# A change to a kernel

A Trainium2 kernel in Tile. Each change is traced through the code before it is run; then its result is given, and at the end why.

## The inputs

From the reference program:

~~~python
D_MODEL = 1024
BATCH = 1
SEQ = 1024
DEPTH = 1
PLE_DIM = 256
MIX_WIDTH = D_MODEL
POOL_WIDTH = MIX_WIDTH // 2
POOL_WINDOWS = (2, 4, 8, 16)
N_POOL_GROUPS = len(POOL_WINDOWS)
POOL_GROUP = POOL_WIDTH // N_POOL_GROUPS
HEAD_DIM = 64
ATTN_WIDTH = MIX_WIDTH - POOL_WIDTH
N_Q_HEADS = ATTN_WIDTH // HEAD_DIM
N_KV_HEADS = 2
GQA_GROUP = N_Q_HEADS // N_KV_HEADS
KV_WIDTH = N_KV_HEADS * HEAD_DIM
IN_WIDTH = POOL_WIDTH + ATTN_WIDTH + 2 * KV_WIDTH
WINDOW = 128
BLOCK = 128
D_FF = 4 * D_MODEL
LN_EPS = 1e-5
DEEPNORM_ALPHA = (2 * DEPTH) ** 0.25
DEEPNORM_BETA = (8 * DEPTH) ** -0.25
NEG_INF = -1e30
kernel_name = "hymba_pool_swa_deepnorm_layer"
_drawn_inputs = setup_inputs
def setup_inputs(seed: int = 0) -> dict:
    key = jax.random.key(seed)
    ks = jax.random.split(key, 16)
    f32 = jnp.float32
    def nrm(k, shape, std):
        return jax.random.normal(k, shape, f32) * std
    return {
        "x": nrm(ks[0], (BATCH, SEQ, D_MODEL), 1.0),
        "p": nrm(ks[1], (DEPTH, BATCH, SEQ, PLE_DIM), 1.0),
        "w_in": nrm(ks[2], (DEPTH, D_MODEL, IN_WIDTH), D_MODEL ** -0.5),
        "w_pool": nrm(ks[3], (DEPTH, N_POOL_GROUPS, POOL_GROUP, POOL_GROUP), POOL_GROUP ** -0.5),
        "pool_scale": 1.0 + nrm(ks[4], (DEPTH, POOL_WIDTH), 0.1),
        "attn_sinks": nrm(ks[5], (DEPTH, N_Q_HEADS), 0.5),
        "w_out": nrm(ks[6], (DEPTH, MIX_WIDTH, D_MODEL), MIX_WIDTH ** -0.5 * DEEPNORM_BETA),
        "ln1_g": 1.0 + nrm(ks[7], (DEPTH, D_MODEL), 0.05),
        "ln1_b": nrm(ks[8], (DEPTH, D_MODEL), 0.02),
        "w_ff1": nrm(ks[9], (DEPTH, D_MODEL, D_FF), D_MODEL ** -0.5),
        "w_ff2": nrm(ks[10], (DEPTH, D_FF, D_MODEL), D_FF ** -0.5 * DEEPNORM_BETA),
        "ln2_g": 1.0 + nrm(ks[11], (DEPTH, D_MODEL), 0.05),
        "ln2_b": nrm(ks[12], (DEPTH, D_MODEL), 0.02),
        "w_ple": nrm(ks[13], (DEPTH, PLE_DIM, D_MODEL), PLE_DIM ** -0.5),
        "w_ple_gate": nrm(ks[14], (DEPTH, D_MODEL, D_MODEL), D_MODEL ** -0.5),
        "b_ple_gate": nrm(ks[15], (DEPTH, D_MODEL), 0.02),
    }
def setup_inputs(seed=0):
    import zlib
    import numpy as np
    out = dict(_drawn_inputs(seed))
    spreads = {}
    factors = {'attn_sinks': 8.0, 'ln1_b': 3.163, 'ln2_b': 3.22, 'b_ple_gate': 8.0}
    for name, (base, spread) in spreads.items():
        noise = np.random.default_rng([zlib.crc32(name.encode()), seed]).standard_normal(out[name].shape)
        drawn = base * np.exp(spread * noise) if base else spread * noise
        out[name] = __import__('jax').numpy.asarray(drawn.astype(out[name].dtype))
    for name, factor in factors.items():
        out[name] = (out[name] * factor).astype(out[name].dtype)
    return out
~~~

## The kernel

This version passes the check below.

~~~python
import math
from contextlib import ExitStack
import concourse.bass as bass
import concourse.tile as tile
from concourse import mybir
from concourse.masks import make_identity
from concourse._compat import with_exitstack
F32 = mybir.dt.float32
F32R = mybir.dt.float32r
AF = mybir.ActivationFunctionType
ALU = mybir.AluOpType
P = 128
D = 1024
S = 1024
HALF = 512
NT = S // P
NK = D // P
DFF = 4096
NF = DFF // P
FG = 4
PLE = 256
NH = 8
HD = 64
LN_EPS = 1e-5
ALPHA = 2.0 ** 0.25
WINDOWS = (2, 4, 8, 16)
PAD = 16
SLOPES = [2.0 ** -(h + 1) for h in range(NH)]
@with_exitstack
def layer(ctx, tc, xT, x, pT, w_in, w_pool, pscale, sinks, w_out, ln1, w1, w2, ln2, w_ple, w_gate, bgate, bias, rcount, out):
    nc = tc.nc
    cp = ctx.enter_context(tc.tile_pool(name="cp", bufs=1))
    sb = ctx.enter_context(tc.tile_pool(name="sb", bufs=1))
    ps = ctx.enter_context(tc.tile_pool(name="ps", bufs=1, space=bass.MemoryType.PSUM))
    uid = [0]
    def nm(s):
        uid[0] += 1
        return f"{s}_{uid[0]}"
    def big(shape, dt=F32R):
        return sb.tile(shape, dt, tag="c", bufs=6, name=nm("c"))
    def wt(shape, dt=F32R):
        return sb.tile(shape, dt, tag="w", bufs=7, name=nm("w"))
    def nat(shape, dt=F32):
        return sb.tile(shape, dt, tag="n", bufs=8, name=nm("n"))
    def stage(shape):
        return sb.tile(shape, F32, tag="st", bufs=2, name=nm("st"))
    def tmp(shape, dt=F32):
        return sb.tile(shape, dt, tag="tmp", bufs=5, name=nm("tmp"))
    def small(shape):
        return sb.tile(shape, F32, tag="sm", bufs=12, name=nm("sm"))
    def acc_ps():
        return ps.tile([P, HALF], F32, tag="mm", bufs=3, name=nm("mm"))
    def tr_ps():
        return ps.tile([P, 4, P], F32, tag="pt", bufs=2, name=nm("pt"))
    def high(dst, src, scale=None):
        if scale is None:
            nc.scalar.copy(out=dst, in_=src)
        else:
            nc.scalar.mul(out=dst, in_=src, mul=scale)
    def low(eng, dst, src, hi):
        eng.tensor_tensor(out=dst, in0=src, in1=hi.bitcast(F32), op=ALU.subtract)
    def load_split(dst_h, dst_l, src, shape, eng, st=None):
        st = stage(shape) if st is None else st
        nc.sync.dma_start(out=st, in_=src)
        high(dst_h, st)
        low(eng, dst_l, st, dst_h)
    def mm3(o, ah, al, bh, bl, first, last):
        nc.tensor.matmul(o, ah, bh, start=first, stop=False)
        nc.tensor.matmul(o, ah, bl, start=False, stop=False)
        nc.tensor.matmul(o, al, bh, start=False, stop=last)
    ident = cp.tile([P, P], F32, name="ident")
    make_identity(nc, ident)
    mhalf = cp.tile([P, 1], F32, name="mhalf")
    nc.vector.memset(mhalf, -0.5)
    xs = [[big([P, 2, 4, HALF]) for _ in range(2)] for _ in range(2)]
    def load_x(t):
        for kp in range(4):
            d = xs[t][kp // 2][:, :, (kp % 2) * 2 : (kp % 2) * 2 + 2, :]
            load_split(d[:, 0], d[:, 1], xT[t, kp], None, nc.vector, nat([P, 2, HALF]))
    def load_win(c, eng):
        w = wt([P, 2, NK, P])
        load_split(w[:, 0], w[:, 1], w_in[c], [P, NK, P], eng)
        return w
    def z_tile(w, t):
        o = acc_ps()
        for k in range(NK):
            xk = xs[t][k // 4]
            mm3(o, w[:, 0, k, :], w[:, 1, k, :], xk[:, 0, k % 4, :], xk[:, 1, k % 4, :], k == 0, k == NK - 1)
        return o
    wK = load_win(0, nc.vector)
    load_x(0)
    load_x(1)
    sink_sb = cp.tile([P, NH], F32, name="sink_sb")
    nc.sync.dma_start(out=sink_sb, in_=sinks.partition_broadcast(P))
    psc = cp.tile([P, 4], F32, name="psc")
    nc.sync.dma_start(out=psc, in_=pscale)
    rc = cp.tile([P, PAD], F32, name="rc")
    nc.sync.dma_start(out=rc, in_=rcount.partition_broadcast(P))
    KH = [wt([P, 2, 2, HALF]) for _ in range(2)]
    for t in range(2):
        o = z_tile(wK, t)
        for g in range(2):
            r = slice(g * HD, (g + 1) * HD)
            high(KH[t][0:HD, 0, g, :], o[r, :])
            high(KH[t][HD:P, 0, g, :], o[r, :])
            low(nc.vector, KH[t][0:HD, 1, g, :], o[r, :], KH[t][0:HD, 0, g, :])
            low(nc.vector, KH[t][HD:P, 1, g, :], o[r, :], KH[t][HD:P, 0, g, :])
    VV = wt([P, NT, 2, 2, HD])
    wV = load_win(1, nc.gpsimd)
    for t in range(2):
        o = z_tile(wV, t)
        vt = tmp([P, HALF])
        nc.scalar.copy(out=vt, in_=o)
        pv = tr_ps()
        for b in range(4):
            nc.tensor.transpose(pv[:, b, :], vt[:, b * P : (b + 1) * P], ident)
        v4 = pv.rearrange("p b (g d) -> p b g d", g=2)
        dst = VV[:, 4 * t : 4 * t + 4]
        for g in range(2):
            high(dst[:, :, g, 0, :], v4[:, :, g, :])
            low(nc.vector, dst[:, :, g, 1, :], v4[:, :, g, :], dst[:, :, g, 0, :])
    QQ = [[None] * 4 for _ in range(2)]
    for j in range(4):
        w = load_win(2 + j, nc.gpsimd)
        for t in range(2):
            o = z_tile(w, t)
            q = nat([P, 2, HALF], F32R)
            QQ[t][j] = q
            for i in range(2):
                r = slice(i * HD, (i + 1) * HD)
                sc = HD ** -0.5 / SLOPES[2 * j + i]
                high(q[0:HD, i, :], o[r, :], sc)
                nc.vector.scalar_tensor_tensor(
                    out=q[HD:P, i, :], in0=o[r, :], scalar=sc, in1=q[0:HD, i, :].bitcast(F32),
                    op0=ALU.mult, op1=ALU.subtract,
                )
    nd = cp.tile([P, 2 * P], F32, name="nd")
    nc.sync.dma_start(out=nd, in_=bias)
    mixA = [big([P, 2, 4, HALF]) for _ in range(2)]
    def attention(n):
        t, c = n // 4, (n % 4) * P
        yt = tmp([P, 4, P])
        lo = 0 if n else 1
        for g in range(2):
            s = ps.tile([P, 4, 2 * P], F32, tag="s", bufs=1, name=nm("s"))
            for i in range(4):
                h = 4 * g + i
                ql = QQ[t][h // 2][:, h % 2, c : c + P]
                if n % 4:
                    parts = [(slice(0, 2 * P), KH[t], c - P, 2 * P)]
                elif n:
                    parts = [(slice(0, P), KH[t - 1], HALF - P, P), (slice(P, 2 * P), KH[t], c, P)]
                else:
                    parts = [(slice(P, 2 * P), KH[t], c, P)]
                for dst, kt, k0, kn in parts:
                    nc.tensor.matmul(s[:, i, dst], ql, kt[:, 0, g, k0 : k0 + kn], start=True, stop=False)
                    nc.tensor.matmul(s[:, i, dst], ql, kt[:, 1, g, k0 : k0 + kn], start=False, stop=True)
            e = tmp([P, 4, 2 * P + 4])
            k0 = lo * P
            st = small([P, 12])
            for i in range(4):
                h = 4 * g + i
                nc.vector.tensor_tensor_reduce(
                    out=e[:, i, k0 : 2 * P], in0=s[:, i, k0 : 2 * P], in1=nd[:, k0 : 2 * P],
                    scale=SLOPES[h], scalar=sink_sb[:, h : h + 1], op0=ALU.add, op1=ALU.max, accum_out=st[:, i : i + 1],
                )
            nc.gpsimd.tensor_copy(out=e[:, :, 2 * P], in_=sink_sb[:, 4 * g : 4 * g + 4])
            nc.vector.tensor_scalar(out=st[:, 4:8], in0=st[:, 0:4], scalar1=-1.0, scalar2=None, op0=ALU.mult)
            den = small([P, 8])
            for i in range(4):
                nc.scalar.activation(
                    out=e[:, i, k0 : 2 * P + 1], in_=e[:, i, k0 : 2 * P + 1], func=AF.Exp,
                    bias=st[:, 4 + i : 5 + i], scale=1.0, accum_out=den[:, i : i + 1],
                )
            nc.vector.reciprocal(out=den[:, 4:8], in_=den[:, 0:4])
            for i in range(4):
                nc.vector.tensor_scalar(
                    out=e[:, i, k0 : 2 * P], in0=e[:, i, k0 : 2 * P], scalar1=den[:, 4 + i : 5 + i], scalar2=None, op0=ALU.mult
                )
            av = ps.tile([P, HALF], F32, tag="av", bufs=1, name=nm("av"))
            for kb in range(lo, 2):
                pt = tr_ps()
                for i in range(4):
                    nc.tensor.transpose(pt[:, i, :], e[:, i, kb * P : (kb + 1) * P], ident)
                pp = tmp([P, 2, 4, P], F32R)
                high(pp[:, 0], pt)
                low(nc.vector, pp[:, 1], pt, pp[:, 0])
                blk = n - 1 + kb
                nc.tensor.matmul(av, VV[:, blk, g], pp[:, 0], start=(kb == lo), stop=False)
                nc.tensor.matmul(av, VV[:, blk, g], pp[:, 1], start=False, stop=(kb == 1))
            yl = tmp([HD, HALF])
            nc.scalar.copy(out=yl, in_=av[HD:P, :])
            nc.vector.tensor_tensor(
                out=yt[g * HD : (g + 1) * HD].rearrange("p a b -> p (a b)"), in0=av[0:HD, :], in1=yl, op=ALU.add
            )
        m = mixA[t]
        high(m[:, 0, :, c : c + P], yt)
        low(nc.gpsimd, m[:, 1, :, c : c + P], yt, m[:, 0, :, c : c + P])
    mixP = [big([P, 2, 4, HALF]) for _ in range(2)]
    wp = cp.tile([P, 2, 4, P], F32R, name="wp")
    halo = cp.tile([P, 4, PAD], F32, name="halo")
    nc.gpsimd.memset(halo, 0.0)
    wP = [None] * 4
    def pooling(gi, t):
        win = WINDOWS[gi]
        o = z_tile(wP[gi], t)
        u = tmp([P, PAD + HALF])
        nc.gpsimd.tensor_copy(out=u[:, 0:PAD], in_=halo[:, gi, :])
        nc.scalar.copy(out=u[:, PAD:], in_=o)
        if t == 0:
            nc.gpsimd.tensor_copy(out=halo[:, gi, :], in_=u[:, HALF : HALF + PAD])
        sums = tmp([P, 2, PAD + HALF])
        cur, a, side = 1, u, 0
        while cur < win:
            d0 = 2 * cur - 1
            b = sums[:, side, :]
            nc.gpsimd.tensor_tensor(out=b[:, d0:], in0=a[:, d0:], in1=a[:, d0 - cur : PAD + HALF - cur], op=ALU.add)
            a, side, cur = b, 1 - side, 2 * cur
        dd = sums[:, side, PAD:]
        nc.vector.scalar_tensor_tensor(
            out=dd, in0=a[:, PAD:], scalar=1.0 / win, in1=u[:, PAD:], op0=ALU.mult, op1=ALU.subtract
        )
        if t == 0:
            f = win - 1
            nc.gpsimd.tensor_tensor(out=dd[:, 0:f], in0=a[:, PAD : PAD + f], in1=rc[:, 0:f], op=ALU.mult)
            nc.gpsimd.tensor_tensor(out=dd[:, 0:f], in0=dd[:, 0:f], in1=u[:, PAD : PAD + f], op=ALU.subtract)
        dT = tmp([P, 2, HALF], F32R)
        high(dT[:, 0], dd)
        low(nc.gpsimd, dT[:, 1], dd, dT[:, 0])
        y = acc_ps()
        mm3(y, wp[:, 0, gi, :], wp[:, 1, gi, :], dT[:, 0], dT[:, 1], True, True)
        m = mixP[t]
        high(m[:, 0, gi, :], y, psc[:, gi : gi + 1])
        nc.vector.scalar_tensor_tensor(
            out=m[:, 1, gi, :], in0=y, scalar=psc[:, gi : gi + 1], in1=m[:, 0, gi, :].bitcast(F32),
            op0=ALU.mult, op1=ALU.subtract,
        )
    for n in range(4):
        attention(n)
    load_split(wp[:, 0], wp[:, 1], w_pool, [P, 4, P], nc.gpsimd)
    for gi in (3, 2, 1, 0):
        wP[gi] = load_win(6 + gi, nc.gpsimd)
        pooling(gi, 0)
    for n in range(4, NT):
        attention(n)
    for gi in (3, 2, 1, 0):
        pooling(gi, 1)
    hn = [None] * NT
    hT = [[None] * 2 for _ in range(2)]
    g1 = None
    def layer_norm(y, gb):
        st = small([P, 2, 6])
        for i in range(2):
            nc.vector.bn_stats(out=st[:, i, :], in_=y[:, i * HALF : (i + 1) * HALF])
        mv = small([P, 8])
        nc.vector.bn_aggr(out=mv[:, 0:2], in_=st.rearrange("p a b -> p (a b)"))
        v, r0, e, r = mv[:, 2:3], mv[:, 3:4], mv[:, 4:5], mv[:, 5:6]
        nc.vector.tensor_scalar(out=v, in0=mv[:, 1:2], scalar1=LN_EPS, scalar2=None, op0=ALU.add)
        nc.gpsimd.tensor_tensor(out=r0, in0=v, in1=mhalf, op=ALU.pow)
        nc.vector.scalar_tensor_tensor(out=e, in0=r0, scalar=v, in1=r0, op0=ALU.mult, op1=ALU.mult)
        nc.vector.tensor_scalar(out=e, in0=e, scalar1=-0.5, scalar2=1.5, op0=ALU.mult, op1=ALU.add)
        nc.vector.tensor_tensor(out=r, in0=r0, in1=e, op=ALU.mult)
        nc.vector.tensor_scalar(out=y, in0=y, scalar1=mv[:, 0:1], scalar2=r, op0=ALU.subtract, op1=ALU.mult)
        nc.vector.tensor_tensor(out=y, in0=y, in1=gb[:, 0, :], op=ALU.mult)
        nc.gpsimd.tensor_tensor(out=y, in0=y, in1=gb[:, 1, :], op=ALU.add)
    def transpose_split(y, dsts):
        for j in range(2):
            pt = tr_ps()
            for k in range(4):
                kt = 4 * j + k
                nc.tensor.transpose(pt[:, k, :], y[:, kt * P : (kt + 1) * P], ident)
            dh, dl = dsts(j)
            high(dh, pt)
            low(nc.vector, dl, pt, dh)
    for dh in range(2):
        wo = []
        for kp in range(4):
            w = wt([P, 2, 2, HALF])
            load_split(w[:, 0], w[:, 1], w_out[dh, kp], [P, 2, HALF], nc.gpsimd)
            wo.append(w)
        if dh == 1:
            g1 = wt([P, 2, D], F32)
            nc.sync.dma_start(out=g1, in_=ln1.partition_broadcast(P))
        for n in range(NT):
            t, c = n // 4, (n % 4) * P
            if dh == 0:
                hn[n] = nat([P, D])
            xt = stage([P, HALF])
            nc.sync.dma_start(out=xt, in_=x[n * P : (n + 1) * P, dh * HALF : (dh + 1) * HALF])
            o = acc_ps()
            for k in range(NK):
                m = (mixP if k < 4 else mixA)[t]
                w = wo[k // 2]
                mm3(o, m[:, 0, k % 4, c : c + P], m[:, 1, k % 4, c : c + P], w[:, 0, k % 2, :], w[:, 1, k % 2, :], k == 0, k == NK - 1)
            nc.vector.scalar_tensor_tensor(
                out=hn[n][:, dh * HALF : (dh + 1) * HALF], in0=xt, scalar=ALPHA, in1=o, op0=ALU.mult, op1=ALU.add
            )
            if dh == 1:
                layer_norm(hn[n], g1)
                if n % 4 == 0:
                    hT[t] = [big([P, 2, 4, HALF]) for _ in range(2)]
                transpose_split(hn[n], lambda j: (hT[t][j][:, 0, :, c : c + P], hT[t][j][:, 1, :, c : c + P]))
    g2 = b3 = None
    wg, wl, pTs = [], [], []
    for G in range(NF // FG):
        ff = [big([P, 2, FG, HALF]) for _ in range(2)]
        for i in range(FG):
            w = wt([P, 2, NK, P])
            load_split(w[:, 0], w[:, 1], w1[G * FG + i], [P, NK, P], nc.gpsimd)
            for t in range(2):
                o = acc_ps()
                for k in range(NK):
                    hk = hT[t][k // 4]
                    mm3(o, w[:, 0, k, :], w[:, 1, k, :], hk[:, 0, k % 4, :], hk[:, 1, k % 4, :], k == 0, k == NK - 1)
                r = tmp([P, 2, HALF])
                nc.scalar.activation(out=r[:, 0], in_=o, func=AF.Relu)
                nc.gpsimd.tensor_tensor(out=r[:, 1], in0=r[:, 0], in1=r[:, 0], op=ALU.mult)
                high(ff[t][:, 0, i, :], r[:, 1])
                low(nc.vector, ff[t][:, 1, i, :], r[:, 1], ff[t][:, 0, i, :])
        w2s = []
        for i in range(FG):
            w = wt([P, 2, D])
            load_split(w[:, 0], w[:, 1], w2[(G * FG + i) * P : (G * FG + i + 1) * P, :], [P, D], nc.gpsimd)
            w2s.append(w)
        last = G == NF // FG - 1
        if last:
            g2 = wt([P, 2, D], F32)
            nc.sync.dma_start(out=g2, in_=ln2.partition_broadcast(P))
            b3 = wt([P, D], F32)
            nc.sync.dma_start(out=b3, in_=bgate.partition_broadcast(P))
        for n in range(NT):
            t, c = n // 4, (n % 4) * P
            for dh in range(2):
                cs = slice(dh * HALF, (dh + 1) * HALF)
                o = acc_ps()
                for i in range(FG):
                    mm3(o, ff[t][:, 0, i, c : c + P], ff[t][:, 1, i, c : c + P], w2s[i][:, 0, cs], w2s[i][:, 1, cs], i == 0, i == FG - 1)
                if G == 0:
                    nc.vector.scalar_tensor_tensor(out=hn[n][:, cs], in0=hn[n][:, cs], scalar=ALPHA, in1=o, op0=ALU.mult, op1=ALU.add)
                else:
                    nc.vector.tensor_tensor(out=hn[n][:, cs], in0=hn[n][:, cs], in1=o, op=ALU.add)
            if last:
                layer_norm(hn[n], g2)
    for k in range(2):
        w = wt([P, 2, D])
        load_split(w[:, 0], w[:, 1], w_ple[k * P : (k + 1) * P, :], [P, D], nc.gpsimd)
        wl.append(w)
        w = wt([P, 2, S])
        load_split(w[:, 0], w[:, 1], pT[k * P : (k + 1) * P, :], [P, S], nc.gpsimd)
        pTs.append(w)
    for kp in range(4):
        w = big([P, 2, 2, D])
        for k in range(2):
            load_split(w[:, 0, k], w[:, 1, k], w_gate[(2 * kp + k) * P : (2 * kp + k + 1) * P, :], [P, D], nc.gpsimd)
        wg.append(w)
    for n in range(NT):
        h2 = big([P, 2, NK, P])
        transpose_split(hn[n], lambda j: (h2[:, 0, 4 * j : 4 * j + 4, :], h2[:, 1, 4 * j : 4 * j + 4, :]))
        for dh in range(2):
            cs = slice(dh * HALF, (dh + 1) * HALF)
            pl = acc_ps()
            for k in range(2):
                pk = pTs[k][:, :, n * P : (n + 1) * P]
                mm3(pl, pk[:, 0], pk[:, 1], wl[k][:, 0, cs], wl[k][:, 1, cs], k == 0, k == 1)
            gt = acc_ps()
            for k in range(NK):
                w = wg[k // 2]
                mm3(gt, h2[:, 0, k, :], h2[:, 1, k, :], w[:, 0, k % 2, cs], w[:, 1, k % 2, cs], k == 0, k == NK - 1)
            sg = tmp([P, HALF])
            nc.vector.tensor_tensor(out=sg, in0=b3[:, cs], in1=gt, op=ALU.add)
            nc.scalar.activation(out=sg, in_=sg, func=AF.Sigmoid)
            nc.vector.tensor_tensor(out=sg, in0=sg, in1=pl, op=ALU.mult)
            nc.vector.tensor_tensor(out=sg, in0=sg, in1=hn[n][:, cs], op=ALU.add)
            nc.sync.dma_start(out=out[n * P : (n + 1) * P, cs], in_=sg)
_NAMES = ["xT", "x", "pT", "w_in", "w_pool", "pscale", "sinks", "w_out", "ln1", "w1", "w2", "ln2", "w_ple", "w_gate", "bgate", "bias", "rcount"]
def _layout(x, p, w_in, w_pool, pool_scale, attn_sinks, w_out, ln1_g, ln1_b, w_ff1, w_ff2, ln2_g, ln2_b, w_ple, w_ple_gate, b_ple_gate):
    import numpy as np
    x, p, w_in, w_pool, w_out, w_ff1, w_ff2, w_ple, w_ple_gate = (np.asarray(a) for a in (x, p, w_in, w_pool, w_out, w_ff1, w_ff2, w_ple, w_ple_gate))
    xT = x[0].T.reshape(4, 2, P, 2, HALF).transpose(3, 0, 2, 1, 4)
    win = w_in[0].reshape(NK, P, 10, P).transpose(2, 1, 0, 3)[[8, 9, 4, 5, 6, 7, 0, 1, 2, 3]]
    wpool = w_pool[0].transpose(1, 0, 2)
    psc = np.asarray(pool_scale)[0].reshape(4, P).T
    rows = np.concatenate([np.arange(512)] + [512 + h * HD + np.arange(HD) for i in range(4) for h in (i, 4 + i)])
    wo = w_out[0][rows].reshape(4, 2, P, 2, HALF).transpose(3, 0, 2, 1, 4)
    w1 = w_ff1[0].reshape(NK, P, NF, P).transpose(2, 1, 0, 3)
    dist = np.arange(P)[:, None] + P - np.arange(2 * P)[None, :]
    band = (dist >= 0) & (dist < P)
    bias = np.where(band, -dist, -1e33).astype(np.float32)
    rcount = (1.0 / np.arange(1, PAD + 1)).astype(np.float32)
    return {
        "xT": xT, "x": x[0], "pT": p[0, 0].T, "w_in": win, "w_pool": wpool, "pscale": psc, "sinks": np.asarray(attn_sinks)[0],
        "w_out": wo, "ln1": np.stack([np.asarray(ln1_g)[0], np.asarray(ln1_b)[0]]), "w1": w1, "w2": w_ff2[0],
        "ln2": np.stack([np.asarray(ln2_g)[0], np.asarray(ln2_b)[0]]), "w_ple": w_ple[0], "w_gate": w_ple_gate[0],
        "bgate": np.asarray(b_ple_gate)[0], "bias": bias, "rcount": rcount,
    }
def kernel(**inputs):
    import numpy as np
    import concourse.bacc as bacc
    from concourse.bass_utils import run_bass_kernel_spmd
    nc = bacc.Bacc("TRN2", target_bir_lowering=False, num_devices=1, dynamic_dma_scratch_size=1024)
    arrays, args = {}, []
    laid = _layout(**inputs)
    for name in _NAMES:
        a = np.ascontiguousarray(laid[name])
        arrays[f"in_{name}"] = a
        args.append(nc.dram_tensor(f"in_{name}", a.shape, mybir.dt.from_np(a.dtype), kind="ExternalInput").ap())
    out = nc.dram_tensor("out_0", (S, D), F32, kind="ExternalOutput").ap()
    with tile.TileContext(nc) as tc:
        layer(tc, *args, out)
    r = run_bass_kernel_spmd(nc, [arrays], core_ids=[0])
    return r.results[0]["out_0"].reshape(1, S, D)
~~~

## The check

Each version is built for the chip and then run in the instruction-level simulator with its race detector on. The run must end, and the outputs must be finite and agree with the reference within bounds. A version can fail by a data race, a semaphore race, a deadlock, NaN or inf, wrong values, a read of memory that it has not written, or a refusal by the build. The simulator fills memory that was never written with NaN and refuses most reads of bytes that still belong to an earlier tile. Tile gives a tile its slot at its first write; tiles of one tag take their slots in the order in which the code first writes them, while other ready work may be reordered; a deadlock over slots is found when the kernel is built. The race detector takes semaphore waits and drains, with what follows from them, as order. Queue order serves between TensorE's matmuls and transposes, except in the row-tile case below; on another engine it does not order a compute instruction's write after an earlier compute instruction's read, whatever the distance. It also counts as data races, when nothing orders them, two engines on one PSUM bank and 32-partition quadrant, reads included; two matmuls from different row tiles of one tiling mode into one bank and quadrant; and two Pool instructions in which different Q7 cores both read or both write the same 16 partitions, the cores being counted from each operand's start partition. A wait on an engine's compute instruction covers its earlier compute instructions. Most reads of SBUF or PSUM bytes last written under another tensor's name are refused, padding included.

## Change 1, to the kernel above

~~~diff
--- before.py
+++ after.py
@@ -39,19 +39,29 @@
     def big(shape, dt=F32R):
         return sb.tile(shape, dt, tag="c", bufs=6, name=nm("c"))
     def wt(shape, dt=F32R):
-        return sb.tile(shape, dt, tag="w", bufs=7, name=nm("w"))
+        return sb.tile(shape, dt, tag="w", bufs=2, name=nm("w"))
+    def keep(shape, dt=F32R):
+        return sb.tile(shape, dt, tag="k", bufs=3, name=nm("k"))
     def nat(shape, dt=F32):
         return sb.tile(shape, dt, tag="n", bufs=8, name=nm("n"))
     def stage(shape):
         return sb.tile(shape, F32, tag="st", bufs=2, name=nm("st"))
     def tmp(shape, dt=F32):
-        return sb.tile(shape, dt, tag="tmp", bufs=5, name=nm("tmp"))
+        return sb.tile(shape, dt, tag="tmp", bufs=1, name=nm("tmp"))
+    def row(shape, dt=F32):
+        return sb.tile(shape, dt, tag="h", bufs=6, name=nm("h"))
     def small(shape):
-        return sb.tile(shape, F32, tag="sm", bufs=12, name=nm("sm"))
+        return sb.tile(shape, F32, tag="sm", bufs=10, name=nm("sm"))
     def acc_ps():
-        return ps.tile([P, HALF], F32, tag="mm", bufs=3, name=nm("mm"))
+        return ps.tile([P, HALF], F32, tag="mm", bufs=4, name=nm("mm"))
+    turn = [0]
+    def acc_any():
+        turn[0] += 1
+        if turn[0] % 6 < 4:
+            return acc_ps()
+        return ps.tile([P, HALF], F32, tag="s", bufs=2, name=nm("s"))
     def tr_ps():
-        return ps.tile([P, 4, P], F32, tag="pt", bufs=2, name=nm("pt"))
+        return ps.tile([P, 4, P], F32, tag="pt", bufs=1, name=nm("pt"))
     def high(dst, src, scale=None):
         if scale is None:
             nc.scalar.copy(out=dst, in_=src)
@@ -77,53 +87,45 @@
         for kp in range(4):
             d = xs[t][kp // 2][:, :, (kp % 2) * 2 : (kp % 2) * 2 + 2, :]
             load_split(d[:, 0], d[:, 1], xT[t, kp], None, nc.vector, nat([P, 2, HALF]))
-    def load_win(c, eng):
+    def z_tile(c, t, eng=None):
         w = wt([P, 2, NK, P])
-        load_split(w[:, 0], w[:, 1], w_in[c], [P, NK, P], eng)
-        return w
-    def z_tile(w, t):
+        load_split(w[:, 0], w[:, 1], w_in[c], [P, NK, P], nc.vector)
+        if c == 0 and t == 0:
+            load_x(0)
         o = acc_ps()
         for k in range(NK):
             xk = xs[t][k // 4]
             mm3(o, w[:, 0, k, :], w[:, 1, k, :], xk[:, 0, k % 4, :], xk[:, 1, k % 4, :], k == 0, k == NK - 1)
         return o
-    wK = load_win(0, nc.vector)
-    load_x(0)
-    load_x(1)
-    sink_sb = cp.tile([P, NH], F32, name="sink_sb")
-    nc.sync.dma_start(out=sink_sb, in_=sinks.partition_broadcast(P))
-    psc = cp.tile([P, 4], F32, name="psc")
-    nc.sync.dma_start(out=psc, in_=pscale)
-    rc = cp.tile([P, PAD], F32, name="rc")
-    nc.sync.dma_start(out=rc, in_=rcount.partition_broadcast(P))
-    KH = [wt([P, 2, 2, HALF]) for _ in range(2)]
-    for t in range(2):
-        o = z_tile(wK, t)
+    KH = [None] * 2
+    def keys(t):
+        o = z_tile(0, t, nc.vector)
+        KH[t] = keep([P, 2, 2, HALF])
         for g in range(2):
             r = slice(g * HD, (g + 1) * HD)
             high(KH[t][0:HD, 0, g, :], o[r, :])
             high(KH[t][HD:P, 0, g, :], o[r, :])
             low(nc.vector, KH[t][0:HD, 1, g, :], o[r, :], KH[t][0:HD, 0, g, :])
             low(nc.vector, KH[t][HD:P, 1, g, :], o[r, :], KH[t][HD:P, 0, g, :])
-    VV = wt([P, NT, 2, 2, HD])
-    wV = load_win(1, nc.gpsimd)
-    for t in range(2):
-        o = z_tile(wV, t)
-        vt = tmp([P, HALF])
+    VV = [None]
+    def values(t):
+        o = z_tile(1, t)
+        if t == 0:
+            VV[0] = keep([P, NT, 2, 2, HD])
+        vt = row([P, HALF])
         nc.scalar.copy(out=vt, in_=o)
         pv = tr_ps()
         for b in range(4):
             nc.tensor.transpose(pv[:, b, :], vt[:, b * P : (b + 1) * P], ident)
         v4 = pv.rearrange("p b (g d) -> p b g d", g=2)
-        dst = VV[:, 4 * t : 4 * t + 4]
+        dst = VV[0][:, 4 * t : 4 * t + 4]
         for g in range(2):
             high(dst[:, :, g, 0, :], v4[:, :, g, :])
             low(nc.vector, dst[:, :, g, 1, :], v4[:, :, g, :], dst[:, :, g, 0, :])
     QQ = [[None] * 4 for _ in range(2)]
-    for j in range(4):
-        w = load_win(2 + j, nc.gpsimd)
-        for t in range(2):
-            o = z_tile(w, t)
+    def queries(t):
+        for j in range(4):
+            o = z_tile(2 + j, t)
             q = nat([P, 2, HALF], F32R)
             QQ[t][j] = q
             for i in range(2):
@@ -134,89 +136,88 @@
                     out=q[HD:P, i, :], in0=o[r, :], scalar=sc, in1=q[0:HD, i, :].bitcast(F32),
                     op0=ALU.mult, op1=ALU.subtract,
                 )
-    nd = cp.tile([P, 2 * P], F32, name="nd")
-    nc.sync.dma_start(out=nd, in_=bias)
-    mixA = [big([P, 2, 4, HALF]) for _ in range(2)]
+    mixA = [None] * 2
     def attention(n):
         t, c = n // 4, (n % 4) * P
-        yt = tmp([P, 4, P])
+        yt = sb.tile([P, 4, P], F32, tag="y", bufs=2, name=nm("y"))
         lo = 0 if n else 1
+        k0 = lo * P
         for g in range(2):
-            s = ps.tile([P, 4, 2 * P], F32, tag="s", bufs=1, name=nm("s"))
-            for i in range(4):
-                h = 4 * g + i
-                ql = QQ[t][h // 2][:, h % 2, c : c + P]
-                if n % 4:
-                    parts = [(slice(0, 2 * P), KH[t], c - P, 2 * P)]
-                elif n:
-                    parts = [(slice(0, P), KH[t - 1], HALF - P, P), (slice(P, 2 * P), KH[t], c, P)]
-                else:
-                    parts = [(slice(P, 2 * P), KH[t], c, P)]
-                for dst, kt, k0, kn in parts:
-                    nc.tensor.matmul(s[:, i, dst], ql, kt[:, 0, g, k0 : k0 + kn], start=True, stop=False)
-                    nc.tensor.matmul(s[:, i, dst], ql, kt[:, 1, g, k0 : k0 + kn], start=False, stop=True)
-            e = tmp([P, 4, 2 * P + 4])
-            k0 = lo * P
-            st = small([P, 12])
-            for i in range(4):
-                h = 4 * g + i
-                nc.vector.tensor_tensor_reduce(
-                    out=e[:, i, k0 : 2 * P], in0=s[:, i, k0 : 2 * P], in1=nd[:, k0 : 2 * P],
-                    scale=SLOPES[h], scalar=sink_sb[:, h : h + 1], op0=ALU.add, op1=ALU.max, accum_out=st[:, i : i + 1],
-                )
+            e = sb.tile([P, 4, 2 * P + 1], F32, tag="e", bufs=2, name=nm("e"))
+            st = small([P, 16])
+            for j in range(2):
+                s = ps.tile([P, 2, 2 * P], F32, tag="s", bufs=2, name=nm("s"))
+                for i in range(2):
+                    ql = QQ[t][2 * g + j][:, i, c : c + P]
+                    if n % 4:
+                        parts = [(slice(0, 2 * P), KH[t], c - P, 2 * P)]
+                    elif n:
+                        parts = [(slice(0, P), KH[t - 1], HALF - P, P), (slice(P, 2 * P), KH[t], c, P)]
+                    else:
+                        parts = [(slice(P, 2 * P), KH[t], c, P)]
+                    for dst, kt, kk, kn in parts:
+                        nc.tensor.matmul(s[:, i, dst], ql, kt[:, 0, g, kk : kk + kn], start=True, stop=False)
+                        nc.tensor.matmul(s[:, i, dst], ql, kt[:, 1, g, kk : kk + kn], start=False, stop=True)
+                for i in range(2):
+                    h = 4 * g + 2 * j + i
+                    nc.vector.tensor_tensor_reduce(
+                        out=e[:, 2 * j + i, k0 : 2 * P], in0=s[:, i, k0 : 2 * P], in1=nd[:, k0 : 2 * P],
+                        scale=SLOPES[h], scalar=sink_sb[:, h : h + 1], op0=ALU.add, op1=ALU.max,
+                        accum_out=st[:, 2 * j + i : 2 * j + i + 1],
+                    )
             nc.gpsimd.tensor_copy(out=e[:, :, 2 * P], in_=sink_sb[:, 4 * g : 4 * g + 4])
             nc.vector.tensor_scalar(out=st[:, 4:8], in0=st[:, 0:4], scalar1=-1.0, scalar2=None, op0=ALU.mult)
-            den = small([P, 8])
             for i in range(4):
                 nc.scalar.activation(
                     out=e[:, i, k0 : 2 * P + 1], in_=e[:, i, k0 : 2 * P + 1], func=AF.Exp,
-                    bias=st[:, 4 + i : 5 + i], scale=1.0, accum_out=den[:, i : i + 1],
+                    bias=st[:, 4 + i : 5 + i], scale=1.0, accum_out=st[:, 8 + i : 9 + i],
                 )
-            nc.vector.reciprocal(out=den[:, 4:8], in_=den[:, 0:4])
+            nc.vector.reciprocal(out=st[:, 12:16], in_=st[:, 8:12])
             for i in range(4):
                 nc.vector.tensor_scalar(
-                    out=e[:, i, k0 : 2 * P], in0=e[:, i, k0 : 2 * P], scalar1=den[:, 4 + i : 5 + i], scalar2=None, op0=ALU.mult
+                    out=e[:, i, k0 : 2 * P], in0=e[:, i, k0 : 2 * P], scalar1=st[:, 12 + i : 13 + i], scalar2=None, op0=ALU.mult
                 )
             av = ps.tile([P, HALF], F32, tag="av", bufs=1, name=nm("av"))
             for kb in range(lo, 2):
                 pt = tr_ps()
                 for i in range(4):
                     nc.tensor.transpose(pt[:, i, :], e[:, i, kb * P : (kb + 1) * P], ident)
-                pp = tmp([P, 2, 4, P], F32R)
+                pp = sb.tile([P, 2, 4, P], F32R, tag="pp", bufs=2, name=nm("pp"))
                 high(pp[:, 0], pt)
                 low(nc.vector, pp[:, 1], pt, pp[:, 0])
                 blk = n - 1 + kb
-                nc.tensor.matmul(av, VV[:, blk, g], pp[:, 0], start=(kb == lo), stop=False)
-                nc.tensor.matmul(av, VV[:, blk, g], pp[:, 1], start=False, stop=(kb == 1))
-            yl = tmp([HD, HALF])
-            nc.scalar.copy(out=yl, in_=av[HD:P, :])
+                nc.tensor.matmul(av, VV[0][:, blk, g], pp[:, 0], start=(kb == lo), stop=False)
+                nc.tensor.matmul(av, VV[0][:, blk, g], pp[:, 1], start=False, stop=(kb == 1))
+            yl = sb.tile([P, HALF], F32, tag="yl", bufs=1, name=nm("yl"))
+            nc.scalar.copy(out=yl[0:HD], in_=av[HD:P, :])
             nc.vector.tensor_tensor(
-                out=yt[g * HD : (g + 1) * HD].rearrange("p a b -> p (a b)"), in0=av[0:HD, :], in1=yl, op=ALU.add
+                out=yt[g * HD : (g + 1) * HD].rearrange("p a b -> p (a b)"), in0=av[0:HD, :], in1=yl[0:HD], op=ALU.add
             )
+        if n % 4 == 0:
+            mixA[t] = big([P, 2, 4, HALF])
         m = mixA[t]
         high(m[:, 0, :, c : c + P], yt)
         low(nc.gpsimd, m[:, 1, :, c : c + P], yt, m[:, 0, :, c : c + P])
-    mixP = [big([P, 2, 4, HALF]) for _ in range(2)]
+    mixP = [None] * 2
     wp = cp.tile([P, 2, 4, P], F32R, name="wp")
     halo = cp.tile([P, 4, PAD], F32, name="halo")
     nc.gpsimd.memset(halo, 0.0)
-    wP = [None] * 4
     def pooling(gi, t):
         win = WINDOWS[gi]
-        o = z_tile(wP[gi], t)
-        u = tmp([P, PAD + HALF])
+        o = z_tile(6 + gi, t)
+        u = row([P, PAD + HALF])
         nc.gpsimd.tensor_copy(out=u[:, 0:PAD], in_=halo[:, gi, :])
         nc.scalar.copy(out=u[:, PAD:], in_=o)
         if t == 0:
             nc.gpsimd.tensor_copy(out=halo[:, gi, :], in_=u[:, HALF : HALF + PAD])
-        sums = tmp([P, 2, PAD + HALF])
+        sums = [row([P, PAD + HALF]) for _ in range(2)]
         cur, a, side = 1, u, 0
         while cur < win:
             d0 = 2 * cur - 1
-            b = sums[:, side, :]
+            b = sums[side]
             nc.gpsimd.tensor_tensor(out=b[:, d0:], in0=a[:, d0:], in1=a[:, d0 - cur : PAD + HALF - cur], op=ALU.add)
             a, side, cur = b, 1 - side, 2 * cur
-        dd = sums[:, side, PAD:]
+        dd = sums[side][:, PAD:]
         nc.vector.scalar_tensor_tensor(
             out=dd, in0=a[:, PAD:], scalar=1.0 / win, in1=u[:, PAD:], op0=ALU.mult, op1=ALU.subtract
         )
@@ -229,17 +230,33 @@
         low(nc.gpsimd, dT[:, 1], dd, dT[:, 0])
         y = acc_ps()
         mm3(y, wp[:, 0, gi, :], wp[:, 1, gi, :], dT[:, 0], dT[:, 1], True, True)
+        if mixP[t] is None:
+            mixP[t] = big([P, 2, 4, HALF])
         m = mixP[t]
         high(m[:, 0, gi, :], y, psc[:, gi : gi + 1])
         nc.vector.scalar_tensor_tensor(
             out=m[:, 1, gi, :], in0=y, scalar=psc[:, gi : gi + 1], in1=m[:, 0, gi, :].bitcast(F32),
             op0=ALU.mult, op1=ALU.subtract,
         )
+    keys(0)
+    sink_sb = cp.tile([P, NH], F32, name="sink_sb")
+    nc.sync.dma_start(out=sink_sb, in_=sinks.partition_broadcast(P))
+    psc = cp.tile([P, 4], F32, name="psc")
+    nc.sync.dma_start(out=psc, in_=pscale)
+    rc = cp.tile([P, PAD], F32, name="rc")
+    nc.sync.dma_start(out=rc, in_=rcount.partition_broadcast(P))
+    nd = cp.tile([P, 2 * P], F32, name="nd")
+    nc.sync.dma_start(out=nd, in_=bias)
+    values(0)
+    queries(0)
+    load_split(wp[:, 0], wp[:, 1], w_pool, [P, 4, P], nc.gpsimd)
+    load_x(1)
     for n in range(4):
         attention(n)
-    load_split(wp[:, 0], wp[:, 1], w_pool, [P, 4, P], nc.gpsimd)
+    keys(1)
+    values(1)
+    queries(1)
     for gi in (3, 2, 1, 0):
-        wP[gi] = load_win(6 + gi, nc.gpsimd)
         pooling(gi, 0)
     for n in range(4, NT):
         attention(n)
@@ -247,7 +264,6 @@
         pooling(gi, 1)
     hn = [None] * NT
     hT = [[None] * 2 for _ in range(2)]
-    g1 = None
     def layer_norm(y, gb):
         st = small([P, 2, 6])
         for i in range(2):
@@ -261,8 +277,8 @@
         nc.vector.tensor_scalar(out=e, in0=e, scalar1=-0.5, scalar2=1.5, op0=ALU.mult, op1=ALU.add)
         nc.vector.tensor_tensor(out=r, in0=r0, in1=e, op=ALU.mult)
         nc.vector.tensor_scalar(out=y, in0=y, scalar1=mv[:, 0:1], scalar2=r, op0=ALU.subtract, op1=ALU.mult)
-        nc.vector.tensor_tensor(out=y, in0=y, in1=gb[:, 0, :], op=ALU.mult)
-        nc.gpsimd.tensor_tensor(out=y, in0=y, in1=gb[:, 1, :], op=ALU.add)
+        nc.vector.tensor_tensor(out=y, in0=y, in1=gb[0], op=ALU.mult)
+        nc.gpsimd.tensor_tensor(out=y, in0=y, in1=gb[1], op=ALU.add)
     def transpose_split(y, dsts):
         for j in range(2):
             pt = tr_ps()
@@ -272,67 +288,94 @@
             dh, dl = dsts(j)
             high(dh, pt)
             low(nc.vector, dl, pt, dh)
-    for dh in range(2):
-        wo = []
-        for kp in range(4):
-            w = wt([P, 2, 2, HALF])
-            load_split(w[:, 0], w[:, 1], w_out[dh, kp], [P, 2, HALF], nc.gpsimd)
-            wo.append(w)
-        if dh == 1:
-            g1 = wt([P, 2, D], F32)
-            nc.sync.dma_start(out=g1, in_=ln1.partition_broadcast(P))
-        for n in range(NT):
-            t, c = n // 4, (n % 4) * P
-            if dh == 0:
+    def out_proj(t, dh):
+        blocks = range(4 * t, 4 * t + 4)
+        cs = slice(dh * HALF, (dh + 1) * HALF)
+        if dh == 0:
+            for n in blocks:
                 hn[n] = nat([P, D])
-            xt = stage([P, HALF])
-            nc.sync.dma_start(out=xt, in_=x[n * P : (n + 1) * P, dh * HALF : (dh + 1) * HALF])
-            o = acc_ps()
-            for k in range(NK):
-                m = (mixP if k < 4 else mixA)[t]
-                w = wo[k // 2]
-                mm3(o, m[:, 0, k % 4, c : c + P], m[:, 1, k % 4, c : c + P], w[:, 0, k % 2, :], w[:, 1, k % 2, :], k == 0, k == NK - 1)
-            nc.vector.scalar_tensor_tensor(
-                out=hn[n][:, dh * HALF : (dh + 1) * HALF], in0=xt, scalar=ALPHA, in1=o, op0=ALU.mult, op1=ALU.add
-            )
-            if dh == 1:
-                layer_norm(hn[n], g1)
-                if n % 4 == 0:
-                    hT[t] = [big([P, 2, 4, HALF]) for _ in range(2)]
-                transpose_split(hn[n], lambda j: (hT[t][j][:, 0, :, c : c + P], hT[t][j][:, 1, :, c : c + P]))
+                nc.sync.dma_start(out=hn[n], in_=x[n * P : (n + 1) * P, :])
+        os = [acc_ps() for _ in blocks]
+        for k in range(NK):
+            if k % 2 == 0:
+                w = wt([P, 2, 2, HALF])
+                load_split(w[:, 0], w[:, 1], w_out[dh, k // 2], [P, 2, HALF], nc.vector)
+            m = (mixP if k < 4 else mixA)[t]
+            for n in blocks:
+                c = (n % 4) * P
+                mm3(os[n % 4], m[:, 0, k % 4, c : c + P], m[:, 1, k % 4, c : c + P], w[:, 0, k % 2, :], w[:, 1, k % 2, :], k == 0, k == NK - 1)
+        for n in blocks:
+            nc.vector.scalar_tensor_tensor(out=hn[n][:, cs], in0=hn[n][:, cs], scalar=ALPHA, in1=os[n % 4], op0=ALU.mult, op1=ALU.add)
+    def norm1(t):
+        hT[t] = [big([P, 2, 4, HALF]) for _ in range(2)]
+        for n in range(4 * t, 4 * t + 4):
+            c = (n % 4) * P
+            layer_norm(hn[n], (g1[:, 0, :], g1[:, 1, :]))
+            transpose_split(hn[n], lambda j: (hT[t][j][:, 0, :, c : c + P], hT[t][j][:, 1, :, c : c + P]))
+    out_proj(0, 0)
+    g1 = keep([P, 2, D], F32)
+    nc.sync.dma_start(out=g1, in_=ln1.partition_broadcast(P))
+    out_proj(0, 1)
+    norm1(0)
+    out_proj(1, 0)
+    out_proj(1, 1)
+    norm1(1)
     g2 = b3 = None
-    wg, wl, pTs = [], [], []
-    for G in range(NF // FG):
+    NG = NF // FG
+    def load_w1(f, get=wt):
+        w = get([P, 2, NK, P])
+        load_split(w[:, 0], w[:, 1], w1[f], [P, NK, P], nc.vector)
+        return w
+    def hidden(ff, i, t, w):
+        o = acc_any()
+        for k in range(NK):
+            hk = hT[t][k // 4]
+            mm3(o, w[:, 0, k, :], w[:, 1, k, :], hk[:, 0, k % 4, :], hk[:, 1, k % 4, :], k == 0, k == NK - 1)
+        r = tmp([P, 2, HALF])
+        nc.scalar.activation(out=r[:, 0], in_=o, func=AF.Relu)
+        nc.vector.tensor_tensor(out=r[:, 1], in0=r[:, 0], in1=r[:, 0], op=ALU.mult)
+        high(ff[t][:, 0, i, :], r[:, 1])
+        low(nc.vector, ff[t][:, 1, i, :], r[:, 1], ff[t][:, 0, i, :])
+    for G in range(NG):
         ff = [big([P, 2, FG, HALF]) for _ in range(2)]
-        for i in range(FG):
-            w = wt([P, 2, NK, P])
-            load_split(w[:, 0], w[:, 1], w1[G * FG + i], [P, NK, P], nc.gpsimd)
+        if G == 0:
+            ws = [load_w1(i, keep if i < 2 else wt) for i in range(FG)]
             for t in range(2):
-                o = acc_ps()
-                for k in range(NK):
-                    hk = hT[t][k // 4]
-                    mm3(o, w[:, 0, k, :], w[:, 1, k, :], hk[:, 0, k % 4, :], hk[:, 1, k % 4, :], k == 0, k == NK - 1)
-                r = tmp([P, 2, HALF])
-                nc.scalar.activation(out=r[:, 0], in_=o, func=AF.Relu)
-                nc.gpsimd.tensor_tensor(out=r[:, 1], in0=r[:, 0], in1=r[:, 0], op=ALU.mult)
-                high(ff[t][:, 0, i, :], r[:, 1])
-                low(nc.vector, ff[t][:, 1, i, :], r[:, 1], ff[t][:, 0, i, :])
+                for i in range(FG):
+                    hidden(ff, i, t, ws[i])
+        else:
+            for i in range(FG):
+                w = load_w1(G * FG + i)
+                for t in range(2):
+                    hidden(ff, i, t, w)
         w2s = []
         for i in range(FG):
-            w = wt([P, 2, D])
-            load_split(w[:, 0], w[:, 1], w2[(G * FG + i) * P : (G * FG + i + 1) * P, :], [P, D], nc.gpsimd)
+            w = (keep if i < 3 else wt)([P, 2, D])
+            load_split(w[:, 0], w[:, 1], w2[(G * FG + i) * P : (G * FG + i + 1) * P, :], [P, D], nc.vector)
             w2s.append(w)
-        last = G == NF // FG - 1
+        last = G == NG - 1
         if last:
-            g2 = wt([P, 2, D], F32)
-            nc.sync.dma_start(out=g2, in_=ln2.partition_broadcast(P))
-            b3 = wt([P, D], F32)
+            gb = [sb.tile([P, D], F32, tag="e", bufs=2, name=nm("e")) for _ in range(2)]
+            for i in range(2):
+                nc.sync.dma_start(out=gb[i], in_=ln2[i].partition_broadcast(P))
+            b3 = sb.tile([P, D], F32, tag="pp", bufs=2, name=nm("pp"))
             nc.sync.dma_start(out=b3, in_=bgate.partition_broadcast(P))
+            wg = []
+            for kp in range(4):
+                w = big([P, 2, 2, D])
+                for k in range(2):
+                    load_split(w[:, 0, k], w[:, 1, k], w_gate[(2 * kp + k) * P : (2 * kp + k + 1) * P, :], [P, D], nc.vector)
+                wg.append(w)
+            pTs = []
+            for k in range(2):
+                w = wt([P, 2, S])
+                load_split(w[:, 0], w[:, 1], pT[k * P : (k + 1) * P, :], [P, D], nc.vector)
+                pTs.append(w)
         for n in range(NT):
             t, c = n // 4, (n % 4) * P
             for dh in range(2):
                 cs = slice(dh * HALF, (dh + 1) * HALF)
-                o = acc_ps()
+                o = acc_any()
                 for i in range(FG):
                     mm3(o, ff[t][:, 0, i, c : c + P], ff[t][:, 1, i, c : c + P], w2s[i][:, 0, cs], w2s[i][:, 1, cs], i == 0, i == FG - 1)
                 if G == 0:
@@ -340,33 +383,25 @@
                 else:
                     nc.vector.tensor_tensor(out=hn[n][:, cs], in0=hn[n][:, cs], in1=o, op=ALU.add)
             if last:
-                layer_norm(hn[n], g2)
-    for k in range(2):
-        w = wt([P, 2, D])
-        load_split(w[:, 0], w[:, 1], w_ple[k * P : (k + 1) * P, :], [P, D], nc.gpsimd)
-        wl.append(w)
-        w = wt([P, 2, S])
-        load_split(w[:, 0], w[:, 1], pT[k * P : (k + 1) * P, :], [P, S], nc.gpsimd)
-        pTs.append(w)
-    for kp in range(4):
-        w = big([P, 2, 2, D])
-        for k in range(2):
-            load_split(w[:, 0, k], w[:, 1, k], w_gate[(2 * kp + k) * P : (2 * kp + k + 1) * P, :], [P, D], nc.gpsimd)
-        wg.append(w)
+                layer_norm(hn[n], gb)
+            if last and n == 3:
+                wl = big([P, 2, 2, D])
+                for k in range(2):
+                    load_split(wl[:, 0, k], wl[:, 1, k], w_ple[k * P : (k + 1) * P, :], [P, D], nc.vector)
     for n in range(NT):
-        h2 = big([P, 2, NK, P])
+        h2 = wt([P, 2, NK, P])
         transpose_split(hn[n], lambda j: (h2[:, 0, 4 * j : 4 * j + 4, :], h2[:, 1, 4 * j : 4 * j + 4, :]))
         for dh in range(2):
             cs = slice(dh * HALF, (dh + 1) * HALF)
-            pl = acc_ps()
+            pl = acc_any()
             for k in range(2):
                 pk = pTs[k][:, :, n * P : (n + 1) * P]
-                mm3(pl, pk[:, 0], pk[:, 1], wl[k][:, 0, cs], wl[k][:, 1, cs], k == 0, k == 1)
-            gt = acc_ps()
+                mm3(pl, pk[:, 0], pk[:, 1], wl[:, 0, k, cs], wl[:, 1, k, cs], k == 0, k == 1)
+            gt = acc_any()
             for k in range(NK):
                 w = wg[k // 2]
                 mm3(gt, h2[:, 0, k, :], h2[:, 1, k, :], w[:, 0, k % 2, cs], w[:, 1, k % 2, cs], k == 0, k == NK - 1)
-            sg = tmp([P, HALF])
+            sg = row([P, HALF])
             nc.vector.tensor_tensor(out=sg, in0=b3[:, cs], in1=gt, op=ALU.add)
             nc.scalar.activation(out=sg, in_=sg, func=AF.Sigmoid)
             nc.vector.tensor_tensor(out=sg, in0=sg, in1=pl, op=ALU.mult)
@@ -405,7 +440,7 @@
         arrays[f"in_{name}"] = a
         args.append(nc.dram_tensor(f"in_{name}", a.shape, mybir.dt.from_np(a.dtype), kind="ExternalInput").ap())
     out = nc.dram_tensor("out_0", (S, D), F32, kind="ExternalOutput").ap()
-    with tile.TileContext(nc) as tc:
+    with tile.TileContext(nc, schedule_with_timeline_sim=True) as tc:
         layer(tc, *args, out)
     r = run_bass_kernel_spmd(nc, [arrays], core_ids=[0])
     return r.results[0]["out_0"].reshape(1, S, D)
~~~

### Trace

1. The diff, hunk by hunk.
- Pools: tag `w` goes 7 to 2 slots and `tmp` 5 to 1. New tags are `k` (3) and `h` (6). `sm` goes 12 to 10, PSUM `mm` 3 to 4, `pt` 2 to 1, and `acc_any` shares tag `s` (2).
- `z_tile` loads its own `wt` tile. `keys`, `values` and `queries` become functions of `t`.
- Attention: `s` is halved to `[P, 2, 2 * P]`; `st` is 16 wide and absorbs `den`; new tags `y`, `e`, `pp`, `yl`.
- Pooling uses `row` tiles, and `mixA`/`mixP` are made late. The phases are reordered.
- `out_proj(t, dh)` holds four accumulators; `norm1(t)` is new; `g1` is a `keep` tile.
- FFN: `hidden`, a special G == 0, and `w2s` in `keep` for i < 3. In the last group, `gb` goes in tag `e`, `b3` in `pp`, `wg` in `big`, `pTs` in `wt`.
- Tail: `wl` is one `big`, `h2` moves from `big` to `wt`, and `sg` to `row`.
- TileContext gets `schedule_with_timeline_sim=True`.

2. SBUF space in bytes per partition. c 6 x 16384 = 98304; w 2 x 8192 = 16384; k 3 x 8192 = 24576; n 8 x 4096 = 32768; st 8192; tmp 4096; h 6 x 2112 = 12672; sm 640; y 4096; e 2 x 4128 (4112 rounded to 32) = 8256; pp 8192; yl 2048; cp about 6050 (wp 4096, nd 1024, ident 512, halo 256, small ones). The sum is about 226270. The Trainium skill's SBUF page gives 224 KiB active, 229376 bytes; less the 1024 scratch bytes named in `dynamic_dma_scratch_size`, 228352 remain. It fits by about 2 KiB.

3. PSUM: mm 4, s 2 (2 x 256 x 4 = 2048 bytes, one bank each), pt 1, av 1. That is exactly 8 banks.

4. Tag `c`, in order of first write. xs[0] takes two slots, xs[1] two, mixA[0] the fifth (attention(0)), mixP[0] the sixth (pooling(3, 0)). mixA[1] is first written in attention(4), after the last `xs[0]` read in `pooling(0, 0)`, so xs[0] has freed two slots; mixP[1] takes the other. hT[0] takes the xs[1] pair after `pooling(0, 1)`. hT[1] takes the mixA[0]/mixP[0] pair, free after `out_proj(0, 1)`. ff of G = 0 takes mixA[1]/mixP[1]. In the last group the four `wg` tiles take the hT slots once `hidden` ends. `wl` comes under `last and n == 3`, when ff[0] has had its last read. This tag closes.

5. Tag `k`. KH[0], VV, KH[1] fill three slots. `g1` needs one after out_proj(0, 0); KH[0] was last read by attention(4). ws[0], ws[1] take the slots of VV and KH[1]. w2s[0] takes the slot of `g1`, free after `norm1(1)`; w2s[1] and w2s[2] take those of ws[0] and ws[1]. This closes.

6. Tag `n`. load_x(0) uses 4 slots, QQ[0] 4, load_x(1) the 4 staging slots again, QQ[1] those after that. hn[0..3] and hn[4..7] follow dead tiles. It closes.

7. New reads in attention. For n = 0, k0 = 128, and the score matmuls write only columns 128:256 of `s`; `e` is read from `k0 : 2 * P + 1`, with column 256 written by the gpsimd copy. `st[:, 8:12]` is written by the four activations before the reciprocal reads it. The inner matmul names are `kk`, so `k0` is not overwritten. `yl[0:HD]` is written before it is read. In pooling, `sums[side]` plays the role of the earlier halves, and with win = 2 `dd` is a fresh tile written entirely from `PAD:` on. No unwritten read.

8. out_proj: `hn[n]` is filled by one DMA of the whole row at dh = 0; each half is then scaled once by ALPHA and added to. Each of the four accumulators is its own bank, so one group's start flag does not clear another's bits (the Trainium skill's PSUM page says that the clear covers the whole bank in the quadrants written). `w` is reloaded every second k, with 2 slots. This closes.

9. Tag `w` before the tail. In G = 0, ws[2] and ws[3] hold both slots until `hidden` ends, and nothing before that asks for another. w2s[3] follows. In groups 1 to 7 the four `load_w1` tiles rotate through two slots, each released by its two `hidden` calls. It closes up to here.

10. Tag `w` in the last group. w2s[3] holds one slot until n = 7, dh = 1. `pTs[0]` takes the other. `pTs[1]` must wait for w2s[3]. Do the matmuls that read w2s[3] need pTs[1]? They read ff and w2s only, and the later `wl` load needs a stage slot: pTs[1] can hold one of the two `st` slots, the other remains. So pTs[1] gets its slot after n = 7. No cycle yet.

11. Now both `w` slots hold pTs[0] and pTs[1]. Their readers are in the tail loop:
`pk = pTs[k][:, :, n * P : (n + 1) * P]` feeding `mm3(pl, ...)` for every n from 0 to 7 and both dh. Release of either therefore needs the matmuls of n = 7, dh = 1.
The first tile of the loop is `h2 = wt([P, 2, NK, P])`, a third live tile in a tag of `bufs=2`. Its first write, `high(dh, pt)` in `transpose_split` for n = 0, needs pTs[0] or pTs[1] released.

12. Could reordering run all `pl` matmuls first, freeing pTs before h2? There are 16 `pl` tiles. Each is released only by `nc.vector.tensor_tensor(out=sg, in0=sg, in1=pl, op=ALU.mult)`, which follows the sigmoid of `b3 + gt`, and `gt` reads h2. The PSUM slots open to them are 4 + 2 = 6. The turn counter sharpens it: before the tail there are 64 `hidden` calls and 128 output calls, 192 in all, and 192 % 6 = 0. The first pl is turn 193 (`mm`), the first gt 194 (`mm`), and the next pl 195 (`mm`). First writes within a tag come in code order, so pl 195 stands behind gt 194, which waits for h2. The n = 7 reads of pTs cannot be reached.

13. The cycle is: h2 of n = 0 waits for a `w` slot; the slot waits for `pl` matmuls of n = 7; those wait for PSUM slots and for the first `gt`; `gt` waits for h2. No schedule avoids it, and the timeline option changes only the order of work that is ready.

14. Weighing. The SBUF sum leaves about 2 KiB, so a space refusal is a small risk. The earlier tags, reads and PSUM banks close. The slot cycle of tag `w` is certain on every schedule and would be met while the build allocates slots, before any simulated value exists. The forecast is a deadlock.

Verdict before the run: it deadlocks (chance of passing: 3 in 100).

### Result

The version deadlocked.

~~~text
DeadlockException: Deadlock detected!
Tile pt_830_6750 (needed by I-6751, InstMatmult from kernel.py::287) is waiting for a slot of tag 'pt' of pool 'ps' (bufs=1); all of that tag's slots are held by pt_829_6743.
Tile w_828_6742 (needed by I-6748, InstTensorCopy from kernel.py::67) is waiting for a slot of tag 'w' of pool 'sb' (bufs=2); all of that tag's slots are held by w_789_6395, w_791_6400.
If the tiles on a line above must be live at the same time, raise bufs= for their tag or give some of them another tag.
  line 443, in kernel: with tile.TileContext(nc, schedule_with_timeline_sim=True) as tc:
~~~

## Trying a fix

Steps 11 to 13 found it: w_828_6742 is `h2` of n = 0, and w_789_6395 and w_791_6400 are `pTs[0]` and `pTs[1]`. pt_829_6743 cannot be evacuated into `h2`, so pt_830_6750 waits too. `h2` needs slots outside tag `w`; tag `k` is idle by then.

~~~diff
--- before.py
+++ after.py
@@ -390,5 +390,5 @@
                     load_split(wl[:, 0, k], wl[:, 1, k], w_ple[k * P : (k + 1) * P, :], [P, D], nc.vector)
     for n in range(NT):
-        h2 = wt([P, 2, NK, P])
+        h2 = keep([P, 2, NK, P])
         transpose_split(hn[n], lambda j: (h2[:, 0, 4 * j : 4 * j + 4, :], h2[:, 1, 4 * j : 4 * j + 4, :]))
         for dh in range(2):
~~~

Tag `k` has three slots of 8192 bytes, exactly the size of `h2`, so no space total changes. They come free when the last output matmuls have read `w2s[0]` to `w2s[2]`, and those matmuls need neither `h2` nor `pTs`. Each later `h2` follows an earlier one's `gt` matmuls. The remaining risk is a race or wrong value that the deadlock hid, since no value has been simulated yet. Chance of passing: 88 in 100.

The patched version passed the check.

The run confirms that `h2` in tag `k` ends the slot cycle and that no second fault was hidden; the patched version was not run on a chip. The patch cures the fault and adds no wait beyond tag `k`: the first `h2` is written after the last reads of one of `w2s[0]` to `w2s[2]`. "`h2` needs slots outside tag `w`" is too strong: by the code, moving `pTs` out would also free slots. "Each later `h2` follows an earlier one's `gt` matmuls" holds only from n = 3 on: tag `k` has three slots, so `h2` of n = 1 and n = 2 can take the two left by the other `w2s` tiles. No other place needs mending.

## Why change 1 failed

The rule, from the message and the stated Tile behaviour: tiles of one tag that must be live together must not exceed its `bufs`. A wait for a slot can end only if the holder's last reads do not depend on the waiting tile.

Before the change two things protected these lines. Tag `w` had `bufs=7`, and `h2` came from `big`, whose six slots held the four `wg` tiles and left two for it.

On a chip. The build stops while the instructions are being ordered, so no program exists and nothing reaches a chip.

The trace in hindsight. Step 11 decided it, and step 12 closed the escape by reordering; its count recounts correctly, with 64 + 128 = 192 calls before the tail. The message's line on `pt` was not forecast; it follows from the same wait. The result shows that the build got as far as the tail's instructions, which agrees with the steps that closed the earlier tags. The patched version passed with the same pools, so the narrow SBUF margin of step 2 is enough, and the eight banks of step 3 hold.

To carry over. When a change cuts a tag's `bufs` or moves other tiles into it, count at the head of each loop the tiles of that tag that the whole loop reads plus those that its body must hold at once. Then check whether reordering could free one, given that first writes within a tag keep code order.
